# GLA trunk: placement of the rounded recurrent state in SBUF, and the ordering of its readers against the next head

A Trainium2 kernel in raw Bass, reviewed for correctness before it was run.

## The reference

~~~python
import jax, jax.numpy as jnp
from jax import lax
import numpy as np
D_MODEL = 1024
BATCH = 1
SEQ = 512
DEPTH = 2
CHUNK = 64
N_MIXERS = 2
FOX_HEADS = 16
FOX_HEAD_DIM = D_MODEL // FOX_HEADS
FOX_Q_BLOCK = 128
FOX_IN = 3 * D_MODEL + FOX_HEADS
GLA_HEADS = 4
GLA_KEY_DIM = D_MODEL // 2
GLA_VAL_DIM = D_MODEL
GLA_DK = GLA_KEY_DIM // GLA_HEADS
GLA_DV = GLA_VAL_DIM // GLA_HEADS
GLA_GATE_RANK = 16
GLA_GATE_TAU = 16.0
GLA_IN = 2 * GLA_KEY_DIM + GLA_VAL_DIM + GLA_GATE_RANK + GLA_VAL_DIM
D_FF = 4 * D_MODEL
EPS = 1e-6
N_FOX_LAYERS = (DEPTH + 1) // 2
N_GLA_LAYERS = DEPTH // 2
kernel_name = 'fox_gla_hybrid_trunk'
def rms_norm(x, g):
    xf = x.astype(jnp.float32)
    y = xf * lax.rsqrt(jnp.mean(xf * xf, axis=-1, keepdims=True) + EPS)
    return (y * g.astype(jnp.float32)).astype(x.dtype)
def fox_mixer(h, w_in, b_f, w_out):
    B, S, _ = h.shape
    H, HD, QB = FOX_HEADS, FOX_HEAD_DIM, FOX_Q_BLOCK
    proj = h @ w_in
    q, k, v, f_logit = jnp.split(proj, [D_MODEL, 2 * D_MODEL, 3 * D_MODEL], axis=-1)
    q = q.reshape(B, S, H, HD)
    k = k.reshape(B, S, H, HD)
    v = v.reshape(B, S, H, HD)
    log_f = jax.nn.log_sigmoid((f_logit + b_f).astype(jnp.float32))
    c = jnp.cumsum(log_f, axis=1).transpose(0, 2, 1)
    nqb = S // QB
    q_blocks = q.reshape(B, nqb, QB, H, HD).transpose(1, 0, 3, 2, 4)
    cq_blocks = c.reshape(B, H, nqb, QB).transpose(2, 0, 1, 3)
    t_blocks = jnp.arange(S).reshape(nqb, QB)
    k_pos = jnp.arange(S)
    scale = HD ** -0.5
    def block(args):
        qb, cqb, tb = args
        logits = jnp.einsum('bhqd,bshd->bhqs', qb, k).astype(jnp.float32) * scale
        logits = logits + cqb[..., :, None] - c[:, :, None, :]
        mask = k_pos[None, :] <= tb[:, None]
        logits = jnp.where(mask, logits, -jnp.inf)
        p = jax.nn.softmax(logits, axis=-1)
        return jnp.einsum('bhqs,bshd->bqhd', p.astype(v.dtype), v)
    o = lax.map(block, (q_blocks, cq_blocks, t_blocks))
    o = o.transpose(1, 0, 2, 3, 4).reshape(B, S, D_MODEL)
    return o @ w_out
def gla_mixer(h, w_in, w_gate_up, b_gate, g_norm, w_out):
    B, S, _ = h.shape
    H, DK, DV, C = GLA_HEADS, GLA_DK, GLA_DV, CHUNK
    n = S // C
    proj = h @ w_in
    splits = [GLA_KEY_DIM, 2 * GLA_KEY_DIM, 2 * GLA_KEY_DIM + GLA_VAL_DIM,
              2 * GLA_KEY_DIM + GLA_VAL_DIM + GLA_GATE_RANK]
    q, k, v, z_lr, r = jnp.split(proj, splits, axis=-1)
    g = jax.nn.log_sigmoid((z_lr @ w_gate_up + b_gate).astype(jnp.float32)) / GLA_GATE_TAU
    def to_chunks(t, d):
        return t.astype(jnp.float32).reshape(B, n, C, H, d).transpose(1, 0, 3, 2, 4)
    qc = to_chunks(q, DK) * (DK ** -0.5)
    kc = to_chunks(k, DK)
    vc = to_chunks(v, DV)
    bc = jnp.cumsum(to_chunks(g, DK), axis=3)
    causal = jnp.tril(jnp.ones((C, C), dtype=bool))
    def step(state, inp):
        qj, kj, vj, bj = inp
        diff = bj[:, :, :, None, :] - bj[:, :, None, :, :]
        decay = jnp.exp(jnp.where(causal[:, :, None], diff, -jnp.inf))
        attn = jnp.einsum('bhtk,bhsk,bhtsk->bhts', qj, kj, decay)
        o = jnp.einsum('bhts,bhsv->bhtv', attn, vj) + \
            jnp.einsum('bhtk,bhkv->bhtv', qj * jnp.exp(bj), state)
        b_last = bj[:, :, -1, :]
        k_dec = kj * jnp.exp(b_last[:, :, None, :] - bj)
        state = state * jnp.exp(b_last)[..., None] + jnp.einsum('bhsk,bhsv->bhkv', k_dec, vj)
        return state, o
    state0 = jnp.zeros((B, H, DK, DV), jnp.float32)
    _, o = lax.scan(step, state0, (qc, kc, vc, bc))
    o = o.transpose(1, 0, 3, 2, 4).reshape(B, S, H, DV)
    o = o * lax.rsqrt(jnp.mean(o * o, axis=-1, keepdims=True) + EPS) * g_norm.astype(jnp.float32)
    o = o * jax.nn.silu(r.astype(jnp.float32)).reshape(B, S, H, DV)
    return o.reshape(B, S, D_MODEL).astype(h.dtype) @ w_out
def sqrelu_mlp(h, w_up, w_down):
    return jnp.square(jax.nn.relu(h @ w_up)) @ w_down
def setup_inputs(seed: int = 0) -> dict:
    key = jax.random.key(seed)
    ks = jax.random.split(key, 14)
    D = D_MODEL
    nrm = jax.random.normal
    x = nrm(ks[0], (BATCH, SEQ, D), jnp.float32)
    fox_w_in = nrm(ks[1], (N_FOX_LAYERS, D, FOX_IN), jnp.float32) * D ** -0.5
    fox_b_f = jax.random.uniform(ks[2], (N_FOX_LAYERS, FOX_HEADS), jnp.float32, 0.0, 3.0)
    fox_w_out = nrm(ks[3], (N_FOX_LAYERS, D, D), jnp.float32) * D ** -0.5
    gla_w_in = nrm(ks[4], (N_GLA_LAYERS, D, GLA_IN), jnp.float32) * D ** -0.5
    gla_w_gate_up = nrm(ks[5], (N_GLA_LAYERS, GLA_GATE_RANK, GLA_KEY_DIM), jnp.float32) * GLA_GATE_RANK ** -0.5
    gla_b_gate = 0.1 * nrm(ks[6], (N_GLA_LAYERS, GLA_KEY_DIM), jnp.float32)
    gla_norm_g = 1.0 + 0.05 * nrm(ks[7], (N_GLA_LAYERS, GLA_DV), jnp.float32)
    gla_w_out = nrm(ks[8], (N_GLA_LAYERS, GLA_VAL_DIM, D), jnp.float32) * GLA_VAL_DIM ** -0.5
    mlp_w_up = nrm(ks[9], (DEPTH, D, D_FF), jnp.float32) * D ** -0.5
    mlp_w_down = nrm(ks[10], (DEPTH, D_FF, D), jnp.float32) * D_FF ** -0.5
    norm_mix_g = 1.0 + 0.05 * nrm(ks[11], (DEPTH, D), jnp.float32)
    norm_mlp_g = 1.0 + 0.05 * nrm(ks[12], (DEPTH, D), jnp.float32)
    norm_final_g = 1.0 + 0.05 * nrm(ks[13], (D,), jnp.float32)
    return {'x': x, 'fox_w_in': fox_w_in, 'fox_b_f': fox_b_f, 'fox_w_out': fox_w_out,
            'gla_w_in': gla_w_in, 'gla_w_gate_up': gla_w_gate_up, 'gla_b_gate': gla_b_gate,
            'gla_norm_g': gla_norm_g, 'gla_w_out': gla_w_out,
            'mlp_w_up': mlp_w_up, 'mlp_w_down': mlp_w_down,
            'norm_mix_g': norm_mix_g, 'norm_mlp_g': norm_mlp_g, 'norm_final_g': norm_final_g}
def reference(x, fox_w_in, fox_b_f, fox_w_out, gla_w_in, gla_w_gate_up, gla_b_gate,
              gla_norm_g, gla_w_out, mlp_w_up, mlp_w_down, norm_mix_g, norm_mlp_g,
              norm_final_g):
    h = x
    for i in range(DEPTH):
        j = i // N_MIXERS
        hn = rms_norm(h, norm_mix_g[i])
        if i % N_MIXERS == 0:
            h = h + fox_mixer(hn, fox_w_in[j], fox_b_f[j], fox_w_out[j])
        else:
            h = h + gla_mixer(hn, gla_w_in[j], gla_w_gate_up[j], gla_b_gate[j],
                              gla_norm_g[j], gla_w_out[j])
        h = h + sqrelu_mlp(rms_norm(h, norm_mlp_g[i]), mlp_w_up[i], mlp_w_down[i])
    return rms_norm(h, norm_final_g)
_drawn_inputs = setup_inputs
def setup_inputs(seed=0):
    import zlib
    import numpy as np
    out = dict(_drawn_inputs(seed))
    spreads = {}
    factors = {'gla_b_gate': 2.983, 'gla_norm_g': 3.142}
    for name, (base, spread) in spreads.items():
        noise = np.random.default_rng([zlib.crc32(name.encode()), seed]).standard_normal(out[name].shape)
        drawn = base * np.exp(spread * noise) if base else spread * noise
        out[name] = __import__('jax').numpy.asarray(drawn.astype(out[name].dtype))
    for name, factor in factors.items():
        out[name] = (out[name] * factor).astype(out[name].dtype)
    return out
~~~

## The kernel before

This version read memory that it had not written, or went out of bounds:

~~~text
RuntimeError: Attempt to read data for sbuf tensor kl (id: 54) accessed memory that's potentially conflicting with
  - state_hi_54 (line 159, 
~~~

Parts that the change does not touch are left out, as marked.

~~~python
from contextlib import ExitStack
import concourse.bass as bass
from concourse import mybir
F32 = mybir.dt.float32
F32R = mybir.dt.float32r
BF16 = mybir.dt.bfloat16
I32 = mybir.dt.int32
U8 = mybir.dt.uint8
ALU = mybir.AluOpType
ACT = mybir.ActivationFunctionType
ds = bass.ds
P = 128
S = 512
TB = S // P
D = 1024
KT = D // P
EPS = 1e-6
LO_ROW, GATE_ROWS = 32, 48
Z_LO_ROW, UP_LO_ROW = 64, 96
DFF = 4 * D
FOX_H = 16
FOX_HD = D // FOX_H
PAIRS = FOX_H // 2
GLA_H = 4
GLA_K = D // 2
DK = GLA_K // GLA_H
DV = D // GLA_H
RANK = 16
TAU = 16.0
ROOT_D = 32.0
ROOT_DV = 16.0
assert ROOT_D ** 2 == D and ROOT_DV ** 2 == DV
LEVELS = 7
HALF = P // 2
SCALINGS = 2 * LEVELS - 1
KEYS = (P, 72, 96, 112, 120, 124, 126, 128)
MASKED = 1e30
FAR = 3e38
TRI = P * TB * (TB + 1) // 2
OFF = [P * t * (t + 1) // 2 for t in range(TB)]
SCORES = ((3, 2, 0), (2, 3, 0), (1, 4, 0), (0, 4, 2 * P))
PIECES = (tuple((t, 0, t * P) for t in range(4)),
          tuple((t, 1, (t - 1) * P) for t in range(1, 4)) + ((3, 3, 3 * P),),
          tuple((t, 2, (t - 2) * P) for t in range(2, 4)))
WIDTH = (512, 512, 256)
LEVEL_BANK = (0, 1)
QK_BANK = (0, 6)
GAIN = (0, 2, 1, 3)
SLOTS = 4
UNIT = 2048
V_U = ((0, 1), (3, 4))
QK_U = (2, 5, 6, 7, 8, 9, 10, 11)
V_BANKS = ((0, 1, 2, 3), (5, 6, 7, 1))
FOX_OUT_U = 12
MLP0_U = FOX_OUT_U + 4
GROUPS = DFF // D
WINO_UNITS = 11
U0, U1, U2, U3, W11, T1, T2, W22, T3, W21, T4 = range(WINO_UNITS)
HI_SLOT = (0, 1, 3, 1, 2, 0, 1, 2, 0, 1, 2)
STAGE = (0, 1, 2, 0, 3, 3, 3, 0, 1, 2, 3)
LEFT_FOR = (W21 - WINO_UNITS, T4 - WINO_UNITS, U0, U2, T4 - WINO_UNITS, U1, W11, T1, T2, W22, T3)
WINO_LOADS = ((U0, 0, T3 - WINO_UNITS), (U1, 1, T3 - WINO_UNITS), (U2, 2, T4 - WINO_UNITS),
              (W11, 3, T4 - WINO_UNITS), (U3, 0, U0), (T3, 1, U1), (W21, 2, U2), (W22, 0, U3))
LOADS_PER_SLOT = (3, 2, 2, 1)
A_R1, A_S2, A_S3, A_S4, A_12, A_22, A_11, A_21 = range(8)
PRODUCTS = ((W11, A_11, 4), (T1, A_R1, 6), (T2, A_S2, 4), (W22, A_S4, 6), (T3, A_S3, 4), (W21, A_12, 2), (T4, A_22, 4))
SUMS = ((0, 0, 1), (2, 1, 1), (0, 1, -1), (0, 1, 1), (2, 1, -1), (0, 0, 1), (2, 0, 1))
HB = 2 * P
GLA_U = MLP0_U + GROUPS * WINO_UNITS
GLA_OUT_U = GLA_U + 3 * GLA_H
MLP1_U = GLA_OUT_U + 4
UNITS = MLP1_U + GROUPS * WINO_UNITS
GQK_U = (GLA_U, GLA_U + 4, GLA_U + 6, GLA_U + 9)
GV_U = ((GLA_U + 1, GLA_U + 2), (GLA_U + 7, GLA_U + 8))
GR_U = (GLA_U + 3, GLA_U + 5, GLA_U + 10, GLA_U + 11)
OUT_EARLY = 6
FOX_SLOT = (0, 1, 2, 3, 0, 1, 0, 1, 2, 0, 1, 2, 0, 1, 2, 3)
HEIR_OF = {4: 0, 5: 1, 6: 4, 7: 5, 8: 2, 9: 6, 10: 7, 11: 8, 12: 9, 13: 10, 14: 11, 15: 3}
LEFT_BY = {4: 1, 5: 2, 6: 5, 7: 6, 8: 5, 9: 7, 10: 8, 11: 9, 12: 10, 13: 11, 14: 12, 15: 4,
           GLA_U + 5: GLA_U + 3, GLA_U + 11: GLA_U + 9}
HALVES_OF = {1: ((7, 0),), 2: ((7, 1),), 3: ((8, 0),), 4: ((8, 1),), 5: ((9, 0),), 6: ((9, 1),), 7: ((10, 0),),
             8: ((10, 1),), 9: ((11, 0),), 10: ((11, 1),), 11: ((12, 0), (12, 1)), 12: ((13, 0), (13, 1)),
             13: ((14, 0),), 14: ((14, 1),)}
LOADS_AFTER = {0: (6, 8, 7), 4: (9,), 6: (10,), 8: (11,), 10: (12,), 12: (13,), 14: (14,)}
MOVES = 6
RUN_UP = 40
LAST_WHOLE = FOX_H - 4
HALVED = (7, 8, 9, 10, 11, 12, 13, 14)
# ... lines 89 to 116 left out
FOX_ADDS = 0
MLP0_ADDS = FOX_ADDS + 8
WINO_ADDS = 2 * len(PRODUCTS)
MLP_ADDS = WINO_ADDS * GROUPS
GLA_ADDS = MLP0_ADDS + MLP_ADDS
MLP1_ADDS = GLA_ADDS + 8
ADDS = MLP1_ADDS + MLP_ADDS
U_PARTS = 5
U_LAYER = U_PARTS * GROUPS
ORDER = (tuple(range(KT)), tuple(range(KT)), (4, 5, 6, 7, 0, 1, 2, 3), tuple(range(KT)))
MIDDLE_BANK = (2, 3, 6, 7, 0, 1, 6, 7)
# ... lines 128 to 139 left out
def fox_gla_trunk(nc, x, fox_w_in, fox_b_f, fox_w_out, gla_w_in, gla_w_gate_up, gla_b_gate,
# ... lines 141 to 151 left out
    with ExitStack() as ctx:
        ends = {}
        def sb(name, shape, dt=F32, at=ctx):
            tile = at.enter_context(nc.sbuf_tensor(name, shape, dt))
            ends[name] = nc.sbuf_base
            return tile
        def over(name, shape, last, count):
            return nc.alloc_sbuf_tensor_at(name, shape, F32R, offset=ends[last] - 4 * count)
        def sem(name):
            return ctx.enter_context(nc.semaphore(name))
# ... lines 162 to 203 left out
            rsum = sb("rsum", [P, TB], at=mem)
            rinv = sb("rinv", [P, TB], at=mem)
        with ExitStack() as mem:
            u_raw = sb("u_raw", [P, 2, 8 * HB], at=mem)
            u_hi3 = sb("u_hi3", [P, 3, 7 * HB], F32R, mem)
            u_lo3 = sb("u_lo3", [P, 3, 7 * HB], F32R, mem)
            ge = sb("ge", [P, P], at=mem)
        with ExitStack() as mem:
            o_all = sb("o_all", [P, TB, D], at=mem)
            gq = sb("gq", [P, S], at=mem)
            gk = sb("gk", [P, S], at=mem)
            gv = sb("gv", [P, TB, 2 * DV], F32R, mem)
            gb = sb("gb", [P, GLA_H, S], at=mem)
            decay = sb("decay", [P, 2, S], at=mem)
            ql = sb("ql", [P, 2, S // 2], at=mem)
            kl = sb("kl", [P, 2, S], at=mem)
            restart = sb("restart", [P, TB, P], BF16, mem)
            pair_lo = sb("pair_lo", [P, S], F32R, mem)
            ones_r = sb("ones_r", [P, P], F32R, mem)
            pair_hi = gates_split[:].rearrange("p k n -> p (k n)")
            with ExitStack() as gates:
                zT = sb("zT", [P, S], F32R, gates)
                gup = sb("gup", [P, GLA_K], F32R, gates)
                only = sb("only", [P, TB, P], at=gates)
                root = sb("root", [P, P], at=gates)
            tail = sb("tail", [P, TB - 1, P], at=mem)
            since = sb("since", [P, TB, P], at=mem)
            tailT = sb("tailT", [P, TB - 1, P], F32R, mem)
            state = sb("state", [P, TB - 1, DV], at=mem)
        gv_lo = over("gv_lo", [P, TB, 2 * DV], "w_stage", UNIT)
        tailT_lo = over("tailT_lo", [P, TB - 1, P], "tail", (TB - 1) * P)
        since_lo = over("since_lo", [P, TB - 1, P], "since", (TB - 1) * P)
        state_lo = over("state_lo", [P, TB - 1, DV], "state", (TB - 1) * DV)
        since_hi = over("since_hi", [P, TB - 1, P], "ql", S)
        state_hi = over("state_hi", [P, TB - 1, DV], "kl", 2 * S)
        bank = [ctx.enter_context(nc.psum_tensor(f"bank{i}", [P, S], F32)) for i in range(8)]
        x_loaded = [sem(f"x_loaded{t}") for t in range(TB)]
        gain_loaded, gain_turned, gain_made = sem("gain_loaded"), sem("gain_turned"), sem("gain_made")
        gate_w_loaded, bf_loaded = sem("gate_w_loaded"), sem("bf_loaded")
        gup_loaded, gn_loaded, fgain_loaded = sem("gup_loaded"), sem("gn_loaded"), sem("fgain_loaded")
        out_stored, fgain_scaled = sem("out_stored"), sem("fgain_scaled")
        w_loaded = [sem(f"w_loaded{s}") for s in range(SLOTS)]
        w_hi_half, w_lo_half = sem("w_hi_half"), sem("w_lo_half")
        first_loaded = [sem(f"first_loaded{k}") for k in range(KT // 2)]
        first_hi_made, first_lo_made = sem("first_hi_made"), sem("first_lo_made")
        w_hi_made, w_lo_made, w_begun = sem("w_hi_made"), sem("w_lo_made"), sem("w_begun")
        gate_hi_made, gate_lo_made, f_summed = sem("gate_hi_made"), sem("gate_lo_made"), sem("f_summed")
        pool_step, ident_made, fox_consts_made, causal_made, warmed = (
            sem("pool_step"), sem("ident_made"), sem("fox_consts_made"), sem("causal_made"), sem("warmed"))
        gla_filled, xor_filled, xor_made, xor_cut, masks_made = (
            sem("gla_filled"), sem("xor_filled"), sem("xor_made"), sem("xor_cut"), sem("masks_made"))
        levels_zeroed = sem("levels_zeroed")
        ones_made, pair_made, pair_hi_made, pair_lo_made = (
            sem("ones_made"), sem("pair_made"), sem("pair_hi_made"), sem("pair_lo_made"))
        dve_step, act_step = sem("dve_step"), sem("act_step")
        squared, right_squared, squares_summed = sem("squared"), sem("right_squared"), sem("squares_summed")
        hn_left_made, hn_right_made, hn_turned, hT_hi_made, hT_lo_made = (
            sem("hn_left_made"), sem("hn_right_made"), sem("hn_turned"), sem("hT_hi_made"), sem("hT_lo_made"))
        rstd_made, right_scaled, y_left, y_right = (
            sem("rstd_made"), sem("right_scaled"), sem("y_left"), sem("y_right"))
        mlp_scale_made, h_turned = sem("mlp_scale_made"), sem("h_turned")
        added, sum_done = sem("added"), sem("sum_done")
        t_made, s_made = sem("t_made"), sem("s_made")
        up_done, relu_made, u_made, u_hi_made, u_lo_made = (
            sem("up_done"), sem("relu_made"), sem("u_made"), sem("u_hi_made"), sem("u_lo_made"))
        f_done, f_abs, f_ln, c_made = sem("f_done"), sem("f_abs"), sem("f_ln"), sem("c_made")
        v_done, v_hi_made, v_lo_made = sem("v_done"), sem("v_hi_made"), sem("v_lo_made")
        qk_done, qk_hi_made, qk_lo_made, qk_moved = (
            sem("qk_done"), sem("qk_hi_made"), sem("qk_lo_made"), sem("qk_moved"))
        scores_done, least_made, exp_made, rinv_made = (
            sem("scores_done"), sem("least_made"), sem("exp_made"), sem("rinv_made"))
        probs_act, probs_dve = sem("probs_act"), sem("probs_dve")
        probs_turned, pT_hi_made, pT_lo_made = sem("probs_turned"), sem("pT_hi_made"), sem("pT_lo_made")
        o_done, o_hi_made, o_lo_made = sem("o_done"), sem("o_hi_made"), sem("o_lo_made")
        z_done, z_scaled, z_hi_made, z_lo_made = sem("z_done"), sem("z_scaled"), sem("z_hi_made"), sem("z_lo_made")
        gup_hi_made, gup_lo_made = sem("gup_hi_made"), sem("gup_lo_made")
        only_made, wide_done, wide_copied, grstd_made = (
            sem("only_made"), sem("wide_done"), sem("wide_copied"), sem("grstd_made"))
        gq_done, gk_done, gq_copied, gk_copied = (
            sem("gq_done"), sem("gk_done"), sem("gq_copied"), sem("gk_copied"))
        gate_done, g_abs, g_min, g_ln, gb_made = (
            sem("gate_done"), sem("g_abs"), sem("g_min"), sem("g_ln"), sem("gb_made"))
        gv_done, gv_copied, r_done, tanh_made, silu_made = (
            sem("gv_done"), sem("gv_copied"), sem("r_done"), sem("tanh_made"), sem("silu_made"))
        half_diff, diff_made, decay_made, ql_made, level_done, level_kept, orstd_made = (
            sem("half_diff"), sem("diff_made"), sem("decay_made"), sem("ql_made"), sem("level_done"),
            sem("level_kept"), sem("orstd_made"))
        since_exp, qsince_made, tail_diff, tail_exp, ktail_made, tail_turned, tailT_made = (
            sem("since_exp"), sem("qsince_made"), sem("tail_diff"), sem("tail_exp"), sem("ktail_made"),
            sem("tail_turned"), sem("tailT_made"))
        kv_done, state_made, through_made = sem("kv_done"), sem("state_made"), sem("through_made")
        gv_lo_made, tailT_lo_made, since_hi_made, since_lo_made = (
            sem("gv_lo_made"), sem("tailT_lo_made"), sem("since_hi_made"), sem("since_lo_made"))
        state_hi_made, state_lo_made, attn_hi_made, attn_lo_made = (
            sem("state_hi_made"), sem("state_lo_made"), sem("attn_hi_made"), sem("attn_lo_made"))
        go_done, go_squared, go_made = sem("go_done"), sem("go_squared"), sem("go_made")
        go_turned, goT_hi_made, goT_lo_made = sem("go_turned"), sem("goT_hi_made"), sem("goT_lo_made")
        block = ctx.enter_context(nc.Block())
        def fp(ap):
            return ap.bitcast(F32)
        def flat(ap):
            return ap.rearrange("p c n -> p (c n)")
        probs, pT_hi, pT_lo = w_stage[:, 3, 0:TRI], w_hi[:, 3, 0:TRI], w_lo[:, 3, 0:TRI]
        vo_by_head = vo[:].rearrange("p i (j f d) -> p i j f d", j=TB, f=4)
        def v_part(half, j, lo):
            part = vo_by_head[:, 1 + 4 * half:5 + 4 * half, j, :, :]
            return part[:, :, 1:3, :] if lo else part[:, :, 0:4:3, :]
        def o_part(head, lo):
            first = head % 2 * FOX_HD
            return vo[first:first + FOX_HD, head // 2, lo * S:(lo + 1) * S]
        o_hi, o_lo = vo[:, 0:PAIRS, 0:S], vo[:, 0:PAIRS, S:2 * S]
        causal = gate_w[:].rearrange("p g k n -> p (g k n)").bitcast(BF16)
        fgain = w_stage[:, 0, 0:D]
        xor, other = (gate_w[:, j, :, :].rearrange("p k n -> p (k n)").bitcast(I32) for j in range(2))
        def u_parts(lo, j, first, last):
            three, slot = ((u_hi3, w_hi), (u_lo3, w_lo))[lo]
            return three[:, j, first * HB:last * HB] if j < 3 else slot[:, 3, first * HB:last * HB]
        def raw_parts(j, first, last):
            return u_raw[:, j % 2, first * HB:last * HB]
        glog, rstd_wide, attnT = o_all[:, :, 0:S], o_all[:, :, 3 * DV:3 * DV + P], o_all[:, :, 3 * DV + P:D]
        gup_raw, z_raw = gk, gq[0:GATE_ROWS, :]
        attn_hi, attn_lo = (ap[:, 0:S].rearrange("p (c n) -> p c n", c=TB) for ap in (pair_hi, pair_lo))
        def silu_of(a):
            return o_all[:, :, 2 * DV:3 * DV] if a < 2 else gb[:, 0:2, :].rearrange("p a (t n) -> p (a t) n", t=2)
        def by_block(ap):
            return ap.rearrange("p (c n) -> p c n", c=TB)
        def halves(ap, half):
            two = ap.rearrange("p (n two s) -> p n two s", two=2, s=half)
            return two[:, :, 0, :], two[:, :, 1, :]
        def right_halves(blocks, half):
# ... lines 334 to 343 left out
        def _(sp):
# ... lines 345 to 421 left out
            for c in range(GLA_U, GLA_OUT_U):
# ... lines 423 to 427 left out
                elif c in GR_U:
                    first = 2 * GLA_K + D + RANK + GR_U.index(c) * DV
                    load(0, 0, c, cols(w_stage, stage_of(c), DV), gla_in_d[:, :, first:first + DV])
                else:
                    pair = 0 if c in GV_U[0] else 1
# ... lines 433 to 443 left out
        def _(pool):
# ... lines 445 to 507 left out
            pool.memset(fp(ones_r[:]), 1.0).then_inc(ones_made, 1)
            pool.memset(kl[:], 0.0).then_inc(levels_zeroed, 1)
            for a in range(GLA_H):
                pool.wait_ge(tail_exp, a + 1)
# ... lines 512 to 524 left out
        def _(act):
# ... lines 526 to 799 left out
            def decays(a, lv):
                act.wait_ge(diff_made, a * LEVELS + lv)
                act.activation(decay[:, lv % 2, :], decay[:, lv % 2, :], ACT.Exp, scale=1.0 / TAU).then_inc(decay_made, 1)
            def decays_last(a):
                act.wait_ge(diff_made, (a + 1) * LEVELS)
                act.activation(decay[:, LEVELS % 2, 0:S // 2], decay[:, LEVELS % 2, 0:S // 2], ACT.Exp,
                               scale=1.0 / TAU).then_inc(decay_made, 1)
            def keep_pair(a, lv):
# ... lines 808 to 814 left out
                first, w = (S // 2, S // 2) if lv else (0, S)
                act.activation(pair_hi[:, 0:w], decay[:, lv % 2, first:first + w], ACT.Copy).then_inc(pair_hi_made, 1)
            def since_rounded(a):
                act.wait_ge(qsince_made, a + 1)
                act.wait_ge(level_done, a * (LEVELS + 1) + LEVELS)
                act.activation(since_hi[:], since[:, 1:TB, :], ACT.Copy).then_inc(since_hi_made, 1)
            def state_rounded(a):
                act.wait_ge(state_made, (a + 1) * (TB - 1))
                act.wait_ge(level_done, a * (LEVELS + 1) + LEVELS)
                act.activation(state_hi[:], state[:], ACT.Copy).then_inc(state_hi_made, 1)
            def attn_rounded(a):
                act.wait_ge(level_kept, (a + 1) * (LEVELS + 1))
                act.activation(attn_hi, attnT, ACT.Copy).then_inc(attn_hi_made, 1)
            def tanhs(a, ts=range(TB)):
# ... lines 829 to 831 left out
                for t in ts:
                    act.wait_ge(r_done, a * 2 + t // 2 + 1)
                    act.activation(silu_of(a)[:, t, :], bank[4 + t // 2][:, t % 2 * DV:(t % 2 + 1) * DV], ACT.Tanh,
                                   scale=half_rstd[:, t:t + 1]).then_inc(tanh_made, 1)
            def turn_tail(a):
# ... lines 837 to 850 left out
            def squares(a):
                for c in range(TB):
                    if c % 2 == 0:
                        act.wait_ge(go_done, a * 2 + (c // 2 + 1))
                    act.activation(o_all[:, c, a * DV:(a + 1) * DV], bank[2 + c // 2][:, (c % 2) * DV:(c % 2 + 1) * DV],
                                   ACT.Square, scale=1.0 / ROOT_DV, accum_out=oss[:, c:c + 1]).then_inc(go_squared, 1)
            c = GLA_U
# ... lines 858 to 959 left out
        def _(pe):
# ... lines 961 to 1074 left out
            def mlp(layer, c, adds):
# ... lines 1076 to 1080 left out
                def product(g, n):
# ... lines 1082 to 1088 left out
                    for i, (k, t) in enumerate(places):
# ... lines 1090 to 1097 left out
                        a = pe.matmul(out, xs[0], lo[:, k, :], start=(begins and k == 0), stop=False,
                                      skip_group_check=True)
                        if i == 0:
                            a.then_inc(w_begun, 1)
                        pe.matmul(out, xs[0], hi[:, k, :], start=False, stop=False, skip_group_check=True)
                        a = pe.matmul(out, xs[1], hi[:, k, :], start=False, stop=(k == KT // 2 - 1),
                                      skip_group_check=True)
                        if k == KT // 2 - 1:
                            a.then_inc(sum_done, 1)
# ... lines 1107 to 1132 left out
            def project_v(half):
                for kg, c in enumerate(V_U[half]):
# ... lines 1135 to 1141 left out
                    for t, b in enumerate(V_BANKS[half]):
                        mm = block_of_tokens(bank[b][:], t, unit(0, 0, c), hT, range(4 * kg, 4 * kg + 4), kg == 0,
                                             kg == 1, t == 0, ready_v if half == 0 and t == 0 else None)
                        if kg == 1:
                            mm.then_inc(v_done, 1)
            def ready_v(k):
                pe.wait_ge(hT_lo_made, k + 1)
# ... lines 1149 to 1175 left out
            def project_qk(h, ks):
# ... lines 1177 to 1189 left out
                for k in ks:
                    mm = pe.matmul(to, hi[:, k, h % 2, :], hT_lo[:, k, :], start=(k == 0), stop=False)
                    if k == 0 and h % 2 == 0:
                        mm.then_inc(w_begun, 1)
                    pe.matmul(to, hi[:, k, h % 2, :], hT_hi[:, k, :], start=False, stop=False)
                    mm = pe.matmul(to, lo[:, k, h % 2, :], hT_hi[:, k, :], start=False, stop=(k == KT - 1))
                if ks[-1] == KT - 1:
                    mm.then_inc(qk_done, 1)
            def scores(h):
                pe.wait_ge(qk_moved, (h + 1) * MOVES * 16)
# ... lines 1200 to 1202 left out
                for m, (t, bk, first) in enumerate(SCORES):
                    w = (t + 1) * P
                    to, mine = bank[bk][:, first:first + w], slice(t * P, (t + 1) * P)
                    pe.matmul(to, qa[:, par, mine], ka[:, par, 0:w], start=(m < 3), stop=False, skip_group_check=True)
                    a = pe.matmul(to, qb[0:FOX_HD + 2, par, mine], kb[0:FOX_HD + 2, par, 0:w], start=False, stop=True,
                                  skip_group_check=True)
                    if m != 2:
                        a.then_inc(scores_done, 1)
# ... lines 1211 to 1220 left out
            def values(h):
# ... lines 1222 to 1228 left out
                for part in (pT_hi, pT_lo):
                    for j, at in enumerate((0, 512, 1024, 896)):
                        mm = pe.matmul(bank[1][:, j * P:], vo[:, 1 + h // 2, (2 * j + h % 2) * P:(2 * j + h % 2 + 1) * P],
                                       part[:, at:at + S - j * P], start=(part is pT_hi and j == 0),
                                       stop=(part is pT_lo and j == TB - 1))
                mm.then_inc(o_done, 1)
            def out_early(t, ks):
                kg = ks[0] // 4
# ... lines 1237 to 1285 left out
            def project_gqk(a, part, ks, before=None):
# ... lines 1287 to 1295 left out
                for k in ks:
                    if before:
                        before(k)
                    mm = pe.matmul(to, w[0][:, k, :], hT_lo[:, k, :], start=(k == (ks[0] if before else 0)), stop=False)
                    if k == (ks[0] if before else 0) and part == 0:
                        mm.then_inc(w_begun, 1)
                    pe.matmul(to, w[0][:, k, :], hT_hi[:, k, :], start=False, stop=False)
                    mm = pe.matmul(to, w[1][:, k, :], hT_hi[:, k, :], start=False, stop=(k == (ks[-1] if before else KT - 1)))
                if before or ks[-1] == KT - 1:
                    mm.then_inc((gq_done, gk_done)[part], 1)
            def project_gv(pair, t, kg):
                c, b = GV_U[pair][kg], gv_bank(pair, t)
                if t == 0:
                    split_of(0, 0, c)
                if kg == 0:
# ... lines 1311 to 1317 left out
                    else:
                        pe.wait_ge(gv_lo_made, TB + t - 1)
                mm = block_of_tokens(bank[b][:], t, unit(0, 0, c), hT, range(4 * kg, 4 * kg + 4), kg == 0, kg == 1, t == 0)
                if kg:
                    mm.then_inc(gv_done, 1)
            def project_gr(a, t):
                if t == 0:
                    split_of(0, 0, GR_U[a])
                    pe.wait_ge(gv_lo_made, 3 if a < 2 else 2 * TB)
                if a and t % 2 == 0:
                    pe.wait_ge(silu_made, a * 2 - 1 + t // 2)
                mm = block_of_tokens(bank[4 + t // 2][:, (t % 2) * DV:(t % 2 + 1) * DV], t, unit(0, 0, GR_U[a], DV), hT,
                                     range(KT), True, True, t == 0)
                if t % 2:
                    mm.then_inc(r_done, 1)
            def level(a, lv):
                w, rows = HALF if lv else P, KEYS[lv]
# ... lines 1335 to 1344 left out
                if lv:
                    pe.wait_ge(ql_made, a * SCALINGS + 2 * lv)
                    qs, ks = ql[:, lv % 2, :], kl[:, lv % 2, :]
                if a * (LEVELS + 1) + lv > 1:
                    pe.wait_ge(level_kept, a * (LEVELS + 1) + (lv - 1))
                for t in range(TB):
                    mm = pe.matmul(bank[LEVEL_BANK[lv % 2]][0:rows, t * w:(t + 1) * w], ks[:, t * P:t * P + rows],
                                   qs[:, t * w:(t + 1) * w], start=True, stop=True)
                mm.then_inc(level_done, 1)
            def turn_tail(a):
                pe.wait_ge(ktail_made, a + 1)
                if a:
                    pe.wait_ge(go_made, a * TB)
                for c in range(TB - 1):
                    mm = pe.transpose(bank[2][:, c * P:(c + 1) * P], tail[:, c, :], ident[:])
                mm.then_inc(tail_turned, 1)
            def outer(a):
                pe.wait_ge(tailT_lo_made, a + 1)
                pe.wait_ge(gv_lo_made, TB if a < 2 else 2 * TB)
                part = slice(a % 2 * DV, (a % 2 + 1) * DV)
                for c in range(TB - 1):
                    to = bank[2 + c // 2][:, (c % 2) * DV:(c % 2 + 1) * DV]
                    pe.matmul(to, tailT[:, c, :], gv_lo[:, c, part], start=True, stop=False)
                    pe.matmul(to, tailT[:, c, :], gv[:, c, part], start=False, stop=False)
                    mm = pe.matmul(to, tailT_lo[:, c, :], gv[:, c, part], start=False, stop=True)
                mm.then_inc(kv_done, 1)
            def attend(a):
                part = slice(a % 2 * DV, (a % 2 + 1) * DV)
                to = [bank[2 + c // 2][:, (c % 2) * DV:(c % 2 + 1) * DV] for c in range(TB)]
                pe.wait_ge(since_lo_made, a + 1)
                pe.wait_ge(state_lo_made, a + 1)
                for c in range(1, TB):
                    pe.matmul(to[c], since_hi[:, c - 1, :], state_lo[:, c - 1, :], start=(c < 3), stop=False,
                              skip_group_check=True)
                    pe.matmul(to[c], since_hi[:, c - 1, :], state_hi[:, c - 1, :], start=False, stop=False,
                              skip_group_check=True)
                    pe.matmul(to[c], since_lo[:, c - 1, :], state_hi[:, c - 1, :], start=False, stop=False,
                              skip_group_check=True)
                pe.wait_ge(attn_lo_made, a + 1)
                for c in range(TB):
                    pe.matmul(to[c], attn_hi[:, c, :], gv_lo[:, c, part], start=False, stop=False, skip_group_check=True)
                    pe.matmul(to[c], attn_hi[:, c, :], gv[:, c, part], start=False, stop=False, skip_group_check=True)
                    mm = pe.matmul(to[c], attn_lo[:, c, :], gv[:, c, part], start=False, stop=True, skip_group_check=True)
                    if c % 2:
                        mm.then_inc(go_done, 1)
            def turn_go(k):
                if k < OUT_EARLY:
                    if k < 2:
                        pe.wait_ge(gk_copied, GLA_H)
                        pe.wait_ge(go_made, 3 * TB)
                    elif k < 4:
                        pe.wait_ge(silu_made, 2 * GLA_H + k - 3)
                    else:
                        pe.wait_ge(goT_lo_made, k - 3)
                else:
                    pe.wait_ge(go_made, GLA_H * TB)
                    pe.wait_ge(level_kept, GLA_H * (LEVELS + 1))
                for t in range(TB):
                    mm = pe.transpose(bank[goT_bank(k)][:, t * P:(t + 1) * P], o_all[:, t, k * P:(k + 1) * P], ident[:])
                mm.then_inc(go_turned, 1)
            def out_early(kg, t):
                ks = (range(4), range(4, OUT_EARLY))[kg]
                split_of(0, 0, GLA_OUT_U + kg)
                pe.wait_ge(goT_lo_made, ks[-1] + 1)
                if kg == 0 and t < 2:
                    pe.wait_ge(silu_made, 2 * GLA_H)
                elif kg == 0:
                    pe.wait_ge(goT_lo_made, OUT_EARLY)
                block_of_tokens(bank[4 + t][:], t, unit(0, 0, GLA_OUT_U + kg), hT, ks, kg == 0, False,
                                kg == 0 and t == 0)
            lo, hi = range(KT // 2), range(KT // 2, KT)
            project_gqk(0, 0, ORDER[2], ready_late(2, GLA_ADDS))
# ... lines 1417 to 1419 left out
            for t in range(TB):
                mm = pe.matmul(bank[2][:, t * P:(t + 1) * P], root[:], only[:, t, :], start=True, stop=True)
            mm.then_inc(wide_done, 1)
            project_gqk(0, 1, range(KT))
            pe.wait_ge(gla_filled, 3)
# ... lines 1425 to 1537 left out
        def _(dve):
# ... lines 1539 to 1839 left out
            def gates(a):
                dve.wait_ge(g_min, a + 1)
                dve.wait_ge(g_ln, min(a, 1) + 1)
                mine.then(dve.tensor_tensor(gb[:, a, :], gb[:, a, :], glog[:, a, :], ALU.subtract))
                dve.wait_ge(gla_filled, 4)
                dve.tensor_tensor_scan(gb[:, a, :], flat(restart[:]), gb[:, a, :], 0.0, ALU.mult, ALU.add).then_inc(gb_made, 1)
            def differences(a, lv):
                half = P >> lv
                if lv > 2 or a:
                    dve.wait_ge(ql_made, a * SCALINGS + 2 * max(lv - 2, 0))
                if lv == 2 or lv == 1 and a:
                    dve.wait_ge(pair_lo_made, 2 * a + lv - 1)
                dve.wait_ge(gb_made, a + 1)
                left, right = halves(gb[:, a, :], half)
                to_left, to_right = halves(decay[:, lv % 2, :], half)
                middle = left[:, :, half - 1:half].to_broadcast([P, S // (2 * half), half])
                dve.tensor_tensor(to_left, middle, left, ALU.subtract).then_inc(half_diff, 1)
                dve.tensor_tensor(to_right, right, middle, ALU.subtract).then_inc(diff_made, 1)
            def last_differences(a):
                dve.wait_ge(ql_made, a * SCALINGS + 2 * (LEVELS - 2))
                left, right = halves(gb[:, a, :], 1)
                to = decay[:, LEVELS % 2, 0:S // 2].rearrange("p (n s) -> p n s", s=1)
                dve.tensor_tensor(to, right, left, ALU.subtract).then_inc(diff_made, 1)
            def last_decayed(a):
                dve.wait_ge(decay_made, (a + 1) * LEVELS)
                e, to = (decay[:, LEVELS % 2, j * S // 2:(j + 1) * S // 2].rearrange("p (n s) -> p n s", s=1)
                         for j in range(2))
                dve.tensor_tensor(to, halves(gk[:], 1)[0], e, ALU.mult).then_inc(ql_made, 1)
                dve.wait_ge(ql_made, (a + 1) * SCALINGS)
                dve.tensor_tensor(to, halves(gq[:], 1)[1], to, ALU.mult).then_inc(pair_made, 1)
            def pairs(a):
                dve.wait_ge(gk_copied, a + 1)
                if a:
                    dve.wait_ge(ql_made, a * SCALINGS)
                dve.tensor_tensor(decay[:, 0, :], gq[:], gk[:], ALU.mult).then_inc(pair_made, 1)
            def pairs_lo(a, lv):
                dve.wait_ge(pair_hi_made, 2 * a + (lv > 0) + 1)
                first, w = (S // 2, S // 2) if lv else (0, S)
                dve.tensor_tensor(pair_lo[:, 0:w], decay[:, lv % 2, first:first + w], fp(pair_hi[:, 0:w]),
                                  ALU.subtract).then_inc(pair_lo_made, 1)
            def decayed(a, lv):
                half = P >> lv
                dve.wait_ge(decay_made, a * LEVELS + lv)
                if a and lv == 1:
                    dve.wait_ge(go_done, 2 * a)
                dl, dr = halves(decay[:, lv % 2, :], half)
                dve.tensor_tensor(ql[:, lv % 2, :].rearrange("p (n s) -> p n s", s=half), halves(gq[:], half)[1], dr,
                                  ALU.mult).then_inc(ql_made, 1)
                dve.tensor_tensor(halves(kl[:, lv % 2, :], half)[0], halves(gk[:], half)[0], dl,
                                  ALU.mult).then_inc(ql_made, 1)
            def keep(a, lv):
                dve.wait_ge(level_done, a * (LEVELS + 1) + (lv + 1))
                if lv == 0:
                    got = by_block(bank[LEVEL_BANK[0]][:])
                    dve.tensor_tensor(attnT, got, ident[:].unsqueeze(1).to_broadcast([P, TB, P]),
                                      ALU.mult).then_inc(level_kept, 1)
                else:
                    dve.wait_ge(level_kept, a * (LEVELS + 1) + lv)
                    half = P >> lv
                    dve.memset(turn, 0.0)
                    rows = KEYS[lv]
                    dve.copy_predicated(right_halves(attnT[0:rows], half), right_halves(
                        masks[0:rows, lv - 1, :].unsqueeze(1).to_broadcast([rows, TB, P]), half),
                        bank[LEVEL_BANK[lv % 2]][0:rows, 0:S // 2].rearrange("p (c n s) -> p c n s", c=TB, s=half)).then_inc(
                            level_kept, 1)
            def tail_differences(a):
                b3 = by_block(gb[:, a, :])[:, 0:TB - 1, :]
                dve.tensor_tensor(tail[:], b3[:, :, P - 1:P].to_broadcast([P, TB - 1, P]), b3,
                                  ALU.subtract).then_inc(tail_diff, 1)
# ... lines 1909 to 1919 left out
            def since_residual(a):
                dve.wait_ge(since_hi_made, a + 1)
                dve.tensor_tensor(since_lo[:], since[:, 1:TB, :], fp(since_hi[:]), ALU.subtract).then_inc(since_lo_made, 1)
            def state_residual(a):
                dve.wait_ge(state_hi_made, a + 1)
                dve.tensor_tensor(state_lo[:], state[:], fp(state_hi[:]), ALU.subtract).then_inc(state_lo_made, 1)
            def attn_residual(a):
                dve.wait_ge(attn_hi_made, a + 1)
# ... lines 1928 to 1935 left out
            def states(a):
                dve.wait_ge(kv_done, a + 1)
                dve.tensor_copy(state[:, 0, :], bank[2][:, 0:DV]).then_inc(state_made, 1)
                for c in range(1, TB - 1):
                    dve.wait_ge(through_made, a + 1)
                    dve.wait_ge(state_made, a * (TB - 1) + c)
                    dve.scalar_tensor_tensor(out=state[:, c, :], in0=state[:, c - 1, :], scalar=through[:, c:c + 1],
                                             in1=bank[2 + c // 2][:, (c % 2) * DV:(c % 2 + 1) * DV],
                                             op0=ALU.mult, op1=ALU.add).then_inc(state_made, 1)
            def outputs(a):
                dve.wait_ge(silu_made, a * 2 + 2)
                for j in range(2):
                    dve.wait_ge(orstd_made, a * 2 + (j + 1))
                    for c in (2 * j, 2 * j + 1):
                        dve.scalar_tensor_tensor(out=o_all[:, c, a * DV:(a + 1) * DV],
                                                 in0=bank[2 + j][:, (c % 2) * DV:(c % 2 + 1) * DV],
                                                 scalar=orstd[:, c:c + 1], in1=silu_of(a)[:, c, :],
                                                 op0=ALU.mult, op1=ALU.mult).then_inc(go_made, 1)
# ... lines 1954 to 2137 left out
_INS = ['x', 'fox_w_in', 'fox_b_f', 'fox_w_out', 'gla_w_in', 'gla_w_gate_up', 'gla_b_gate', 'gla_norm_g',
        'gla_w_out', 'mlp_w_up', 'mlp_w_down', 'norm_mix_g', 'norm_mlp_g', 'norm_final_g']
_OUTS = [((1, S, D), 'float32')]
def kernel(**inputs):
# ... lines 2142 to 2147 left out
    for name in _INS:
        a = _np.ascontiguousarray(inputs[name])
        arrays[f"in_{name}_dram"] = a
        args.append(nc.dram_tensor(f"in_{name}_dram", a.shape, _mybir.dt.from_np(a.dtype), kind="ExternalInput").ap())
    for i, (shape, dtype) in enumerate(_OUTS):
        dt = _mybir.dt.from_np(_np.dtype(dtype))
        args.append(nc.dram_tensor(f"out_{i}_dram", shape, dt, kind="ExternalOutput").ap())
# ... lines 2155 to 2159 left out
~~~

## The change

The rounded state `state_hi` used to lie over `kl`, whose zeroed and stale columns the next head still reads. The change lays it over the start of `decay`, which each head rewrites before reading. A new semaphore, `states_used`, rises once per head when TensorE has finished the state products. VectorE waits for it before it writes the next head's first product into `decay`.

~~~diff
--- before.py
+++ after.py
@@ -234,9 +234,9 @@
         tailT_lo = over("tailT_lo", [P, TB - 1, P], "tail", (TB - 1) * P)
         since_lo = over("since_lo", [P, TB - 1, P], "since", (TB - 1) * P)
         state_lo = over("state_lo", [P, TB - 1, DV], "state", (TB - 1) * DV)
         since_hi = over("since_hi", [P, TB - 1, P], "ql", S)
-        state_hi = over("state_hi", [P, TB - 1, DV], "kl", 2 * S)
+        state_hi = over("state_hi", [P, TB - 1, DV], "decay", 2 * S)
         bank = [ctx.enter_context(nc.psum_tensor(f"bank{i}", [P, S], F32)) for i in range(8)]
         x_loaded = [sem(f"x_loaded{t}") for t in range(TB)]
         gain_loaded, gain_turned, gain_made = sem("gain_loaded"), sem("gain_turned"), sem("gain_made")
         gate_w_loaded, bf_loaded = sem("gate_w_loaded"), sem("bf_loaded")
@@ -295,8 +295,9 @@
         gv_lo_made, tailT_lo_made, since_hi_made, since_lo_made = (
             sem("gv_lo_made"), sem("tailT_lo_made"), sem("since_hi_made"), sem("since_lo_made"))
         state_hi_made, state_lo_made, attn_hi_made, attn_lo_made = (
             sem("state_hi_made"), sem("state_lo_made"), sem("attn_hi_made"), sem("attn_lo_made"))
+        states_used = sem("states_used")
         go_done, go_squared, go_made = sem("go_done"), sem("go_squared"), sem("go_made")
         go_turned, goT_hi_made, goT_lo_made = sem("go_turned"), sem("goT_hi_made"), sem("goT_lo_made")
         block = ctx.enter_context(nc.Block())
         def fp(ap):
@@ -1377,10 +1378,11 @@
                     pe.matmul(to[c], since_hi[:, c - 1, :], state_lo[:, c - 1, :], start=(c < 3), stop=False,
                               skip_group_check=True)
                     pe.matmul(to[c], since_hi[:, c - 1, :], state_hi[:, c - 1, :], start=False, stop=False,
                               skip_group_check=True)
-                    pe.matmul(to[c], since_lo[:, c - 1, :], state_hi[:, c - 1, :], start=False, stop=False,
-                              skip_group_check=True)
+                    mm = pe.matmul(to[c], since_lo[:, c - 1, :], state_hi[:, c - 1, :], start=False, stop=False,
+                                   skip_group_check=True)
+                mm.then_inc(states_used, 1)
                 pe.wait_ge(attn_lo_made, a + 1)
                 for c in range(TB):
                     pe.matmul(to[c], attn_hi[:, c, :], gv_lo[:, c, part], start=False, stop=False, skip_group_check=True)
                     pe.matmul(to[c], attn_hi[:, c, :], gv[:, c, part], start=False, stop=False, skip_group_check=True)
@@ -1870,8 +1872,9 @@
             def pairs(a):
                 dve.wait_ge(gk_copied, a + 1)
                 if a:
                     dve.wait_ge(ql_made, a * SCALINGS)
+                    dve.wait_ge(states_used, a)
                 dve.tensor_tensor(decay[:, 0, :], gq[:], gk[:], ALU.mult).then_inc(pair_made, 1)
             def pairs_lo(a, lv):
                 dve.wait_ge(pair_hi_made, 2 * a + (lv > 0) + 1)
                 first, w = (S // 2, S // 2) if lv else (0, S)
~~~

## The check

The check is the build for the chip, then a run in the instruction-level simulator with its race detector on. The run must end, and the outputs must be finite and agree with the reference within bounds. The ways it can end:

A. it passes
B. a data race: two accesses to the same memory (SBUF, PSUM or DRAM) that nothing orders, a PSUM bank conflict among them
C. a semaphore race: a wait that different increments can meet, or an increment or clear that is not ordered with a wait and can change what the wait sees
D. deadlock or hang: instructions wait on each other for ever, whether the build finds the cycle, the simulator stops, or the run times out
E. NaN or inf turns up in an output or on the way
F. wrong values: finite, but they differ from the reference by more than the check allows
G. a read of memory that was never written or still holds another tile's data, or an access out of bounds
H. the build refuses the kernel: no space, an operand or instruction that the hardware rules do not allow, or a check of the builder such as low-precision accumulation
I. the chip stops the program with an error

## The review, before the run

**Geometry.** `decay` is `[P, 2, S]`, 1024 floats per partition. `over(..., "decay", 2 * S)` therefore starts at its first byte. `state_hi` needs 3 × 256 = 768 floats, so it covers `decay[:, 0, 0:512]` and `decay[:, 1, 0:256]`. The last 256 floats stay free. They hold the level-7 pair product that `keep_pair(a, 7)` and `pairs_lo(a, 7)` read, so those reads do not overlap.

**The old fault.** `level` reads `ks[:, t*P:t*P+rows]`, and level 1 has 72 rows. `decayed` writes only the left 64, so columns 64–71 came from `state_hi`. `state_hi` no longer touches `kl`. Those columns now hold memset zeros or finite older values, which the predicated copy discards.

**Stale bytes in `decay`.** `pairs(a)` rewrites all of `decay[:, 0, :]`. `differences(a, 1)` writes both halves of every block of `decay[:, 1, :]`. Each later read therefore finds bytes written under the name `decay`. Safe.

**Write of `state_hi` against the same head's readers.**
- `state_rounded` waits for `level_done` at 8a+7, so levels 0–6 are done. Level 6 waited for `ql_made` at 13a+12, so `decayed(a, 6)` has read `decay[:, 0, :]`. Safe.
- `last_decayed(a)` reads `e`, which is `decay[:, 1, 0:256]`, and raises `ql_made` to 13a+13. The level wait does not cover that.
- The order must come from ScalarE running `keep_pair(a, 7)` before `state_rounded(a)`, or from VectorE running `states(a)` after `last_decayed(a)`. Those call sequences are not shown. `keep_pair` first is the natural order, because level 7 is on the critical path.

**Readers against the next head.**
- The increment is on the third matmul of c=3, the last reader of `state_hi` on TensorE. Matmuls complete in program order, as the Trainium skill's TensorE page states.
- `state_residual(a)` also reads `state_hi`, on VectorE. Its `state_lo_made` gates `attend(a)`, so `states_used` covers it.
- `pairs(a)` waits for `states_used >= a` before writing row 0. Safe.
- `differences(a, 1)` overwrites `state_hi[:, 2, :]` through row 1 and has no such wait. Its own waits, `ql_made` at 13a, `pair_lo_made` at 2a and `gb_made`, say nothing about `attend(a-1)`. It is safe if VectorE issues `pairs(a)` first. Row 0 for level 0 before row 1 for level 1 suggests so. This place deserves the least trust.
- `decays(a, 1)` on ScalarE follows `diff_made`, so it inherits that order.

**Counts.** `states_used` gets one increment per head, 4 in all, from one engine. The waits are 1, 2 and 3, and it is never cleared. The visible declarations come to about 150 semaphores, below the 256 on the core in the Trainium skill's overview, of which some are reserved.

**Deadlock.** `pairs(a)` now needs the first part of `attend(a-1)`, which needs `since_lo_made` and `state_lo_made`, but not `attn_lo_made`. The signal thus comes earlier than `go_done`, and `pairs(a)` may precede `attn_residual(a-1)`. It would hang if `pairs(a)` preceded `since_residual(a-1)` or `state_residual(a-1)` on VectorE, or if earlier TensorE work needed something after `pairs(a)`. No shown line makes such a cycle.

**PSUM.** Flags are unchanged. In `attend`, c=1 and c=2 start banks 2 and 3. Columns for c=3 and c=0 find their bits clear and are overwritten, as the Trainium skill's PSUM page describes.

**Other overlays.** `since_hi` stays over `ql`, which is fully rewritten and guarded by `go_done` in `decayed(a, 1)`. `state_lo` and `since_lo` are same-address residuals. Both are unchanged.

**Numerics.** The arithmetic is the same. Heads 1–3 of the split products lie beyond the old stop in level(1, 1), so a hidden fault there could still surface.

Chances: A 0.60, B 0.18, C 0.01, D 0.07, E 0.02, F 0.06, G 0.04, H 0.01, I 0.01.

Forecast: A.

## The result

The version passed the check. It also gave the right result on a Trainium2 chip.

## Why

**The reader that broke the earlier version.** The earlier run stopped on a read of `kl` whose bytes conflicted with `state_hi`. The code shows how that can happen. `level` reads `ks[:, t * P:t * P + rows]`, and `KEYS` gives 72 rows at level 1. `decayed` writes only the left 64 columns of each block there. `state_hi` reached `kl[:, 1, 0:256]`, so columns 64–71 of the first two blocks could carry its bytes into the next head. The message names neither level nor head, so placing the stop at level 1 of head 1 is an inference.

**Why `decay` can be a host.** No printed read of it is wider than the writes before it. `pairs` writes all of `decay[:, 0, :]`. `differences(a, 1)` writes `to_left` and `to_right`, which together fill `decay[:, 1, :]`. After that, nothing written under the name `state_hi` is left to be read as `decay`.

**Where it lies.** `over("state_hi", ..., "decay", 2 * S)` starts at the first float of `decay` and covers 768 of 1024. The last 256 floats hold the level-7 pair product that `keep_pair` and `pairs_lo` read. A count of `(TB - 1) * DV`, as `state_lo` uses, would start `state_hi` at float 256 and cover that product. `state_rounded` has no shown wait on `pair_lo_made`, so `pairs_lo(a, 7)` might then read overwritten bytes. Not run.

**The write against the same head's readers.** `act.wait_ge(level_done, a * (LEVELS + 1) + LEVELS)` puts levels 0 to 6 behind `state_rounded`. Level 6 itself waited for `ql_made` at 13a + 12, so `decayed(a, 6)` had finished with row 0. The read of `e` in `last_decayed(a)` raises the thirteenth `ql_made`, which that wait does not reach. The order must come from parts that are not printed. The race detector was on and reported nothing, so some order exists; which line gives it is not settled.

**The readers against the next head.** The last TensorE reader of `state_hi` is the third matmul of c = 3, and it carries `mm.then_inc(states_used, 1)`. The VectorE reader, `state_residual`, comes earlier: `attend` waits for `state_lo_made`. `dve.wait_ge(states_used, a)` then meets a signal raised once per head, with waits of 1, 2 and 3. A wait one lower could let `pairs(a)` write while `attend(a - 1)` still reads, unless another order covers it. Not run.

`differences(a, 1)` overwrites the third state block through row 1 without a wait of its own on `states_used`. It is covered if VectorE issues `pairs(a)` before it. The pass agrees with that order, but the calls are not printed.

**No cycle.** The increment stands before `pe.wait_ge(attn_lo_made, a + 1)`. The new wait therefore asks `pairs(a)` for the state products of the head before, and does not itself ask for its attention residual. Waiting on `go_done` instead would also require `attn_residual(a - 1)`, which would hang if VectorE issued that after `pairs(a)`. Not run, and that order is not shown.

**Numbers.** The products and their accumulation flags are unchanged; only an address and an order moved. No run with the new wait left out is shown, so whether the wait was strictly needed, or another order already covered it, stays open.

## On a chip

A simulator pass does not by itself prove what the chip does. The one chip result stated, a right output, found no fault there. This rests on the code and that result.

## The review in hindsight

The forecast was right. The step that decided it was "**Stale bytes in `decay`.**": it checked that `pairs` and `differences(a, 1)` rewrite every column before a read, which is exactly what `kl` lacked. The geometry step gave the second half, by counting 768 floats and finding the level-7 pair product in the 256 left free.

The review gave a data race 0.18 and named `differences(a, 1)` as the place to trust least. That was fair, since the printed waits in that function do not cover `attend(a-1)`, and the call order is left out.

One small overstatement: "beyond the old stop in level(1, 1)" is written as a fact. The printed message names the tensors `kl` and `state_hi`, and no level or head. Level 1 of head 1 is what the code makes likely, not what the message says.

## What to carry to other kernels

When a buffer is laid over another, compare what the host's readers read with what its writers rewrite, column by column; a read wider than the rewrite can meet the guest's bytes, as the earlier run on `kl` shows. Then count the guest's extent against any live part of the host. Last, list every writer of the host in the next trip and find for each one the wait, or the issue order behind a wait, that follows the guest's last reader.
